# A change to a kernel

A Trainium2 kernel in raw Bass for eight cores. Each change is traced through the code before it is run; then its result is given, and at the end why.

## The inputs

From the reference program:

~~~python
D_MODEL = 1024
BATCH = 1
SEQ = 512
DEPTH = 1
GRID_W = 64
CTX_LEN = 256
N_HEADS = 8
QK_NOPE_DIM = 128
ROPE_DIM = 64
V_HEAD_DIM = 128
QK_HEAD_DIM = QK_NOPE_DIM + ROPE_DIM
Q_LORA_RANK = 256
KV_LORA_RANK = 128
ROPE_BASE = 10000.0
ATTN_SCALE = QK_HEAD_DIM ** -0.5
Q_BLOCK = 128
POOL_WINDOWS = (2, 4, 8, 16)
POOL_GROUPS = 4
POOL_WIDTH = D_MODEL
POOL_GROUP_DIM = POOL_WIDTH // POOL_GROUPS
N_BRANCHES = 2
KV_IN = KV_LORA_RANK + ROPE_DIM
Q_OFF = KV_IN
POOL_OFF = Q_OFF + Q_LORA_RANK
GATE_OFF = POOL_OFF + POOL_WIDTH
IN_WIDTH = GATE_OFF + N_BRANCHES * D_MODEL
PEER_HEADS = 8
N_KEYS = 128
N_EXPERTS = N_KEYS * N_KEYS
PEER_QDIM = 256
PEER_HALF = PEER_QDIM // 2
PEER_TOPK = 16
TOKEN_CHUNK = 128
EPS = 1e-6
kernel_name = "hybrid_mla_pool_peer_dit_block"
_drawn_inputs = setup_inputs
def setup_inputs(seed: int = 0) -> dict:
    key = jax.random.key(seed)
    ks = jax.random.split(key, 22)
    f32 = jnp.float32
    def nrm(k, shape, scale):
        return jax.random.normal(k, shape, f32) * scale
    def gain(k, shape):
        return 1.0 + 0.1 * jax.random.normal(k, shape, f32)
    return {
        "x": nrm(ks[0], (BATCH, SEQ, D_MODEL), 1.0),
        "c": nrm(ks[1], (BATCH, D_MODEL), 1.0),
        "ctx": nrm(ks[2], (BATCH, CTX_LEN, D_MODEL), 1.0),
        "c_ctx": nrm(ks[3], (D_MODEL,), 1.0),
        "w_ada": nrm(ks[4], (DEPTH, D_MODEL, 6 * D_MODEL), 0.5 * D_MODEL ** -0.5),
        "b_ada": nrm(ks[5], (DEPTH, 6 * D_MODEL), 0.01),
        "g_mix_pre": gain(ks[6], (DEPTH, D_MODEL)),
        "g_mix_post": gain(ks[7], (DEPTH, D_MODEL)),
        "g_ffn_pre": gain(ks[8], (DEPTH, D_MODEL)),
        "g_ffn_post": gain(ks[9], (DEPTH, D_MODEL)),
        "w_in": nrm(ks[10], (DEPTH, D_MODEL, IN_WIDTH), D_MODEL ** -0.5),
        "g_q_lora": gain(ks[11], (DEPTH, Q_LORA_RANK)),
        "w_uq": nrm(ks[12], (DEPTH, Q_LORA_RANK, N_HEADS * QK_HEAD_DIM), Q_LORA_RANK ** -0.5),
        "g_kv_lora": gain(ks[13], (DEPTH, KV_LORA_RANK)),
        "w_ukv": nrm(ks[14], (DEPTH, KV_LORA_RANK, N_HEADS * (QK_NOPE_DIM + V_HEAD_DIM)), KV_LORA_RANK ** -0.5),
        "w_pool": nrm(ks[15], (DEPTH, POOL_GROUPS, POOL_GROUP_DIM, POOL_GROUP_DIM), POOL_GROUP_DIM ** -0.5),
        "pool_scale": gain(ks[16], (DEPTH, POOL_WIDTH)),
        "w_out": nrm(ks[17], (DEPTH, D_MODEL, D_MODEL), D_MODEL ** -0.5),
        "peer_wq": nrm(ks[18], (DEPTH, D_MODEL, PEER_HEADS * PEER_QDIM), D_MODEL ** -0.5),
        "peer_keys": nrm(ks[19], (DEPTH, 2, N_KEYS, PEER_HALF), PEER_HALF ** -0.5),
        "peer_u": nrm(ks[20], (DEPTH, N_EXPERTS, D_MODEL), D_MODEL ** -0.5),
        "peer_v": nrm(ks[21], (DEPTH, N_EXPERTS, D_MODEL), D_MODEL ** -0.5),
    }
def setup_inputs(seed=0):
    import zlib
    import numpy as np
    out = dict(_drawn_inputs(seed))
    spreads = {}
    factors = {'g_q_lora': 3.154}
    for name, (base, spread) in spreads.items():
        noise = np.random.default_rng([zlib.crc32(name.encode()), seed]).standard_normal(out[name].shape)
        drawn = base * np.exp(spread * noise) if base else spread * noise
        out[name] = __import__('jax').numpy.asarray(drawn.astype(out[name].dtype))
    for name, factor in factors.items():
        out[name] = (out[name] * factor).astype(out[name].dtype)
    return out
~~~

## The kernel

This version passes the check below. Parts that the changes do not touch are left out, as marked.

~~~python
import concourse.bass as bass
from concourse import mybir
from contextlib import ExitStack
F32 = mybir.dt.float32
U32 = mybir.dt.uint32
ALU = mybir.AluOpType
ACT = mybir.ActivationFunctionType
AX = mybir.AxisListType
CORES = 8
P = 128
D = 1024
KC = D // P
T = 512
C = 256
KEYS = T + C
KT = KEYS // P
LT = T // P
OWN = T // CORES
PAD = 8
SPAN = OWN + 2 * PAD
MINE = slice(PAD, PAD + OWN)
H = 8
LAT = 128
ROPE = 64
KV_W = LAT + ROPE
QDIM = 192
SCALE = float(QDIM) ** -0.5
WINDOWS = (2, 4, 8, 16)
PH = 8
HG = PH // 2
NK = 128
TOPK = 16
SLOTS = HG * TOPK
EPS = 1e-6
CHUNK = 2 * D
QUARTER = P // 4
LOWEST = -3.0e38
COLS = {"b_ada": 48, "g_mix_pre": KC, "g_mix_post": KC, "g_ffn_pre": KC, "g_ffn_post": KC,
        "g_q": 2, "g_kv": 1, "eps": 1, "quarter": 2}
COL_AT = {}
# ... lines 41 to 44 left out
NCOLS = _n
TABLES = {"rot_cos": LT * ROPE // 2, "rot_sin": LT * ROPE, "rot_q": 3 * ROPE // 2}
TAB_AT = {}
# ... lines 48 to 51 left out
NTAB = _n
SAME = {"iota": TOPK, "inv_count": len(WINDOWS) * OWN, "inside": SPAN}
SAME_AT = {}
# ... lines 55 to 58 left out
NSAME = _n
NROWS = P + D // 2 + NSAME
_ORDER = ("ada_mix*8 w_lora w_gate*2 uq*2 ada_rows uk w_gate*2 ada_rows w_gate*2 ada_rows w_gate*2 ada_rows "
          "ada_rows w_poolx*2 ada_rows w_poolx*2 ada_rows uv w_pool ada_rows w_out*2 ada_rows w_out*2 ada_rows*3 wq*8 "
          "ada_rows*4")
def _stream():
    seen, stream = {}, []
    for item in _ORDER.split():
        name, _, n = item.partition("*")
        for _ in range(int(n or 1)):
            stream.append((name, seen.get(name, 0), "dve" if name == "ada_rows" else "pe"))
            seen[name] = seen.get(name, 0) + 1
    return stream
STREAM = _stream()
AT = {(n, i): at for at, (n, i, _) in enumerate(STREAM)}
ROUTE_BEFORE = [0, 4, 16, 32]
AT_ONCE = SLOTS - 6
def _use_count(at):
    return sum(1 for _, _, e in STREAM[:at + 1] if e == STREAM[at][2])
class Steps:
    def __init__(self, eng, sem):
        self.eng, self.sem, self.n = eng, sem, 0
    def add(self, ins):
        ins.then_inc(self.sem, 1)
        self.n = self.n + 1
    def sync(self):
        self.eng.wait_ge(self.sem, self.n)
    def link(self, ins):
        self.add(ins)
        self.sync()
def build(nc, a, out):
    ctx = ExitStack()
    with ctx:
        arena_bytes = nc.sbuf_bytes_remaining // 64 * 64
        ctx.enter_context(nc.sbuf_tensor("arena", [P, arena_bytes // 4], F32))
        base = nc.sbuf_base - arena_bytes
        class Region:
            def __init__(self, at):
                self.at = at
            def __call__(self, name, shape, dt=F32):
                n = 4
                for s in shape[1:]:
                    n *= s
                n = (n + 31) // 32 * 32
                assert self.at + n <= arena_bytes, (name, self.at + n, arena_bytes)
                t = nc.alloc_sbuf_tensor_at(name, list(shape), dt, offset=base + self.at)
                self.at += n
                return t
        sb = Region(0)
        ident = sb("ident", [P, P])
        ones = sb("ones", [P, P])
# ... lines 110 to 149 left out
        EARLY = sb.at
        x_t = sb("x_t", [P, KC, KEYS])
        LATE_END = sb.at
        START = sb.at
        w_kv = sb("w_kv", [P, KC, KV_W])
        w_kva = sb("w_kva", [P, KC, 2, KV_W])
        START_END = sb.at
# ... lines 157 to 159 left out
        x_std = sb("x_std", [P, KEYS])
        mod_row_start = sb.at
        mod_row = [sb(f"mod_row{b}", [P, 2 * P]) for b in range(2)]
        x_rs = sb("x_rs", [P, KT])
# ... lines 164 to 166 left out
        kv_start = sb.at
        kv_sb = sb("kv_sb", [P, KT, KV_W])
        rot_a = sb("rot_a", [P, LT, ROPE])
        rot_b = sb("rot_b", [P, LT, ROPE])
        krd = sb("krd", [P, KT, 2, ROPE])
        kv_end = sb.at
        ckvn = sb("ckvn", [P, KT, LAT])
        ckv_t = sb("ckv_t", [P, KEYS])
        kr_t = sb("kr_t", [P, KEYS])
        cq_tok = sb("cq_tok", [P, P])
        cq_sq = sb("cq_sq", [P, 2, OWN])
        cqn = sb("cqn", [P, 2, OWN])
        qr_swap = sb("qr_swap", [P, H // 2, ROPE])
        qr = sb("qr", [P, 2, P])
        p_t_start = sb.at
        p_t = sb("p_t", [P, KT, H * OWN])
        mrg_tok = sb("mrg_tok", [P, D // 2])
        RING_AT = sb.at
        sb = Region(p_t_start)
        sq_x = [sb(f"sq_x{b}", [P, KEYS]) for b in range(2)]
        same_rows = sb("same_rows", [P, NROWS])
        assert sb.at <= RING_AT
        sb = Region(silu_bc_start)
        qn = sb("qn", [P, H * OWN])
        q_lat = sb("q_lat", [P, H * OWN])
        assert sb.at <= x_std_start
        qn_tok = sb("qn_tok", [P, H // 2 * P])
        qr_tok = sb("qr_tok", [P, H // 2, ROPE])
        assert sb.at <= mod_row_start
        o_lat = Region(mod_row_start)("o_lat", [P, H * OWN])
        sb = Region(START)
        prob = [sb(f"prob{b}", [P, KEYS]) for b in range(4)]
        gates = sb("gates", [P, 2, D // 2])
        mrg = sb("mrg", [P, KC, OWN])
        assert sb.at <= START_END
        sb = Region(kv_start)
# ... lines 203 to 207 left out
        sb = Region(EARLY)
# ... lines 209 to 212 left out
        sb = Region(EARLY)
# ... lines 214 to 235 left out
        sb = Region(RING_AT)
        RING = (arena_bytes - RING_AT) // (4 * CHUNK)
        ring = [sb(f"ring{b}", [P, CHUNK]) for b in range(RING)]
        ps = ctx.enter_context(nc.psum_tensor("ps", [P, 8, 512], F32))
        def bank(n, w=512):
            return ps[:, n, 0:w]
        def banks2(n, w):
            return ps[:, n:n + 2, :].rearrange("p a b -> p (a b)")[:, 0:w]
        def tiles(n, w=OWN):
            return ps[:, n, 0:KC * w].rearrange("p (k t) -> p k t", t=w)
        def col(name, n=0):
            return cols[:, COL_AT[name] + n:COL_AT[name] + n + 1]
        def colv(name):
            return cols[:, COL_AT[name]:COL_AT[name] + COLS[name]]
        def table(name):
            return tab[:, TAB_AT[name]:TAB_AT[name] + TABLES[name]]
        def alike(name):
            return same[:, SAME_AT[name]:SAME_AT[name] + SAME[name]]
        def chunk(name, i, parts):
            w = a[name].shape[2]
            return ring[AT[name, i] % RING][:, 0:w].rearrange("p (a b) -> p a b", a=parts)
        def sem(name):
            return ctx.enter_context(nc.semaphore(name))
        rows_loaded, rows_spread, rows_copied = map(sem, ("rows_loaded", "rows_spread", "rows_copied"))
        silu_cleared, ident_ready, fold_ready = map(sem, ("silu_cleared", "ident_ready", "fold_ready"))
        cond_in, cols_in, table_in, keys_in, kv_w_in = map(
            sem, ("cond_in", "cols_in", "table_in", "keys_in", "kv_w_in"))
        x_in = [sem(f"x_in{i}") for i in range(4)]
        ring_in = [sem(f"ring_in{b}") for b in range(RING)]
        rows_in = [sem(f"rows_in{b}") for b in range(RING)]
        pe_used, dve_used, v_used = sem("pe_used"), sem("dve_used"), sem("v_used")
        dve_step, act_step, pool_step = sem("dve_step"), sem("act_step"), sem("pool_step")
        ones_ready, silu_ready, silu_row_done = map(
            sem, ("ones_ready", "silu_ready", "silu_row_done"))
        silu_spread, silu_row_ready = sem("silu_spread"), sem("silu_row_ready")
        sq_ready, sq_used, x_std_ready, xn_ready = map(sem, ("sq_ready", "sq_used", "x_std_ready", "xn_ready"))
        x_std_turned, w_kva_ready = sem("x_std_turned"), sem("w_kva_ready")
        shift_kv_done, shift_kv_ready = sem("shift_kv_done"), sem("shift_kv_ready")
        x_sum_done, x_part_ready = sem("x_sum_done"), sem("x_part_ready")
        mod_rows_ready, mod_done = sem("mod_rows_ready"), sem("mod_done")
        mod_copied, a_mix_ready, h_ready = map(sem, ("mod_copied", "a_mix_ready", "h_ready"))
        kv_done, kv_copied, kv_std_ready, ckvn_ready, kr_ready = map(
            sem, ("kv_done", "kv_copied", "kv_std_ready", "ckvn_ready", "kr_ready"))
        ckv_turned, kr_turned, ckv_t_ready, kr_t_ready = map(
            sem, ("ckv_turned", "kr_turned", "ckv_t_ready", "kr_t_ready"))
        cq_tok_ready, cq_turned = sem("cq_tok_ready"), sem("cq_turned")
        cq_sq_ready, cq_sum_done, cq_std_ready, cqn_ready = map(
            sem, ("cq_sq_ready", "cq_sum_done", "cq_std_ready", "cqn_ready"))
        qn_tok_ready, qr_tok_ready, q_heads_turned = map(sem, ("qn_tok_ready", "qr_tok_ready", "q_heads_turned"))
        qn_ready, qr_ready, q_lat_ready = sem("qn_ready"), sem("qr_ready"), sem("q_lat_ready")
        s_done, max_ready, exp_ready, prob_ready = map(sem, ("s_done", "max_ready", "exp_ready", "prob_ready"))
        pt_turned, pt_even, pt_odd = sem("pt_turned"), sem("pt_even"), sem("pt_odd")
        o_lat_done, o_lat_ready = sem("o_lat_done"), sem("o_lat_ready")
        h_pool_ready, pool_tok_ready, pool_turned, pooled_ready = map(
            sem, ("h_pool_ready", "pool_tok_ready", "pool_turned", "pooled_ready"))
        gates_ready, gp_ready, mrg_tok_ready, mrg_turned, mrg_ready = map(
            sem, ("gates_ready", "gp_ready", "mrg_tok_ready", "mrg_turned", "mrg_ready"))
        y_tok_ready, y_turned = sem("y_tok_ready"), sem("y_turned")
# ... lines 294 to 307 left out
        NCH = len(STREAM)
        def wait_free(eng, at):
            before = at - RING
            if before < 0:
                return
            if before >= NCH:
                eng.wait_ge(v_used, before - NCH + 1)
            else:
                eng.wait_ge(pe_used if STREAM[before][2] == "pe" else dve_used, _use_count(before))
        def wait_chunk(eng, name, i):
            at = AT[name, i]
            eng.wait_ge(ring_in[at % RING], 16 * (at // RING + 1))
        def wait_used(eng, name, i):
            eng.wait_ge(pe_used, _use_count(AT[name, i]))
        block = ctx.enter_context(nc.Block())
        @block.sync
        def _(sp):
            for at, (name, i, _) in enumerate(STREAM):
                if at < 4:
                    sp.dma_start(x_t[:, 2 * at:2 * at + 2, :].rearrange("p k t -> p (k t)"), a["x_t"][at]).then_inc(x_in[at], 16)
                if at == 1:
                    sp.dma_start(w_kv[:, :, :], a["w_kv"]).then_inc(kv_w_in, 16)
                wait_free(sp, at)
                w = a[name].shape[2]
                sp.dma_start(ring[at % RING][:, 0:w], a[name][i]).then_inc(ring_in[at % RING], 16)
            for n in range(2):
                w = slice(n * D // 4, (n + 1) * D // 4)
                sp.wait_ge(out_ready, n + 1)
                sp.dma_start(out[:, w], x_mid_tok[:, w]).then_inc(out_stored, 16)
            sp.wait_ge(out_stored, 32)
        @block.gpsimd
        def _(pool):
            step = Steps(pool, pool_step)
            g = nc.gpsimd
            g.memset(ones[:, :], 1.0).then_inc(ones_ready, 1)
            pool.wait_ge(ones_ready, 1)
            g.affine_select(ident[:, :], ones[:, :], pattern=[[-1, P]], compare_op=ALU.is_equal, fill=0.0, base=0,
                            channel_multiplier=1).then_inc(ident_ready, 1)
            g.memset(silu[:, :, :], 0.0).then_inc(silu_cleared, 1)
            for i in range(4):
                pool.wait_ge(x_in[i], 16)
            step.link(g.tensor_copy(x_own[:, :, :], x_t[:, :, MINE]))
            pool.wait_ge(rows_copied, 1)
            pool.wait_ge(h_ready, KC)
            pool.wait_ge(kv_done, 1)
            inside = alike("inside").unsqueeze(1).to_broadcast([P, KC, SPAN])
            inv = alike("inv_count").rearrange("p (g t) -> p g t", t=OWN)
            step.link(g.tensor_tensor(h_in[:, :, :], h_own[:, :, :], inside, ALU.mult))
            step.link(g.tensor_tensor(win[0][:, :, 1:SPAN], h_in[:, :, 0:SPAN - 1], h_in[:, :, 1:SPAN], ALU.add))
            lo, hi, sh, cur = 1, SPAN, 1, 0
            for n in range(len(WINDOWS)):
                step.link(g.tensor_tensor(h_pool[:, n, :, :], win[cur][:, :, MINE],
                                          inv[:, n, :].unsqueeze(1).to_broadcast([P, KC, OWN]), ALU.mult))
                g.tensor_tensor(h_pool[:, n, :, :], h_pool[:, n, :, :], h_in[:, :, MINE],
                                ALU.subtract).then_inc(h_pool_ready, 1)
                if n < len(WINDOWS) - 1:
                    nl, nh = lo + sh, hi - sh
                    step.link(g.tensor_tensor(win[1 - cur][:, :, nl:nh], win[cur][:, :, nl - sh:nh - sh],
                                              win[cur][:, :, nl + sh:nh + sh], ALU.add))
                    lo, hi, sh, cur = nl, nh, 2 * sh, 1 - cur
            pool.wait_ge(gates_ready, 2)
            pool.wait_ge(rows_copied, 2)
            g.tensor_tensor(gates[:, 1, :], gates[:, 1, :], scale_row[:, :], ALU.mult).then_inc(gp_ready, 1)
            for s in range(SLOTS):
                at = NCH + s
                if s == SLOTS // 2:
                    pool.wait_ge(gcol_ready, 1)
                    g.tensor_tensor(gcol_diag[:, :, :], ident[:, :].unsqueeze(1).to_broadcast([P, KC, P]),
                                    gcol_ffn[:, :].unsqueeze(2).to_broadcast([P, KC, P]), ALU.mult).then_inc(gdiag_ready, 1)
                if s % 8 == 0:
                    pool.wait_ge(idx_ready, s // 8 + 1)
                wait_free(pool, at)
                if s == SLOTS - 1:
                    break
                g.indirect_dma_start(out=ring[at % RING][:, :], out_offset=None, in_=a["experts"],
                                     in_offset=bass.IndirectOffsetOnAxis(ap=idx[:, s:s + 1], axis=0),
                                     ).then_inc(rows_in[s % RING], 16)
            halves = a["experts"].rearrange("e (t d) -> (e t) d", t=2)
            pool.wait_ge(idx_last_ready, 2)
            for n, rows_of in enumerate((rows_in[s % RING], v_last_in)):
                g.indirect_dma_start(out=ring[at % RING][:, n * D:(n + 1) * D], out_offset=None, in_=halves,
                                     in_offset=bass.IndirectOffsetOnAxis(ap=idx_last[n][:, :], axis=0),
                                     ).then_inc(rows_of, 16)
        @block.scalar
        def _(act):
# ... lines 393 to 397 left out
            act.wait_ge(ones_ready, 1)
            f(spare[:, 0:1], ones[:, 0:1], ACT.Silu)
            act.wait_ge(cond_in, 16)
            act.wait_ge(silu_cleared, 1)
            f(silu[:, :, 0:2], cond[:, :, :], ACT.Silu).then_inc(silu_ready, 1)
            f(spare[:, 1:2], ones[:, 0:1], ACT.Sqrt)
            def square(k):
                act.wait_ge(x_in[k // 2], 16)
                if k >= 2:
                    act.wait_ge(sq_used, k - 1)
                f(sq_x[k % 2][:, :], x_t[:, k, :], ACT.Square).then_inc(sq_ready, 1)
            def mod_copy(k):
                wait_used(act, "ada_mix", k)
                if k >= 2:
                    act.wait_ge(mod_done, k - 1)
                f(mod_row[k % 2][:, :], bank(5 + k % 2, 2 * P), ACT.Copy).then_inc(mod_rows_ready, 1)
            def modulate(k):
                act.wait_ge(xn_ready, 1)
                act.wait_ge(a_mix_ready, k + 1)
                f(h_own[:, k, :], h_own[:, k, :], ACT.Identity, scale=a_mix[:, k, 0:1],
                  bias=modc[:, k, 0, 0:1]).then_inc(h_ready, 1)
            act.wait_ge(rows_spread, 1)
            f(same[:, :], bank(7, NSAME), ACT.Copy).then_inc(rows_copied, 1)
            f(scale_row[:, :], bank(4), ACT.Copy).then_inc(rows_copied, 1)
            square(0)
            square(1)
            act.wait_ge(cols_in, 16)
            for k in range(KC):
                mod_copy(k)
                if k < 3:
                    square(2 * k + 2)
                    square(2 * k + 3)
                if k == 2:
                    act.dma_start(tab[:, :], a["tab"]).then_inc(table_in, 16)
                    act.dma_start(keys[:, :, :], a["keys"]).then_inc(keys_in, 16)
                if k == 3:
                    act.wait_ge(sq_used, KC)
                    f(x_std[:, :], banks2(0, KEYS), ACT.Copy).then_inc(x_part_ready, 1)
                if k == 4:
                    act.wait_ge(x_sum_done, 1)
                    f(x_std[:, :], banks2(0, KEYS), ACT.Sqrt, scale=1.0 / (QUARTER * D),
                      bias=col("eps")).then_inc(x_std_ready, 1)
                if k >= 5:
                    modulate(2 * k - 10)
                    modulate(2 * k - 9)
            modulate(KC - 2)
            modulate(KC - 1)
            act.wait_ge(shift_kv_done, 1)
            for at in (0, QUARTER):
                f(shift_kv[at:at + 1, 0:LAT], ps[at:at + 1, 2, 2 * KV_W:2 * KV_W + LAT], ACT.Copy).then_inc(shift_kv_ready, 1)
                f(shift_kv[at:at + 1, LAT:], ps[at:at + 1, 3, 2 * KV_W:2 * KV_W + ROPE], ACT.Copy).then_inc(shift_kv_ready, 1)
            wait_used(act, "w_lora", 0)
            f(cq_tok[:, :], bank(0, P), ACT.Copy).then_inc(cq_tok_ready, 1)
            act.wait_ge(cq_turned, 1)
            f(cq_sq[:, :, :], bank(1, 2 * OWN).rearrange("p (a t) -> p a t", t=OWN), ACT.Square).then_inc(cq_sq_ready, 1)
            for t in range(KT):
                act.wait_ge(kv_copied, t // 2 + 1)
                step.add(f(prob[0][:, t * LAT:(t + 1) * LAT], kv_sb[:, t, 0:LAT], ACT.Square, accum_out=kv_ss[:, t:t + 1]))
            act.wait_ge(cq_sum_done, 1)
            f(tok_std[:, :], bank(7, OWN), ACT.Sqrt, scale=0.5 / P, bias=col("eps")).then_inc(cq_std_ready, 1)
            step.sync()
            f(kv_std[:, :], kv_ss[:, :], ACT.Sqrt, scale=1.0 / LAT, bias=col("eps")).then_inc(kv_std_ready, 1)
            act.wait_ge(ckv_turned, 1)
            f(ckv_t[:, :], banks2(2, KEYS), ACT.Copy).then_inc(ckv_t_ready, 1)
            wait_used(act, "uq", 1)
            f(qn_tok[:, :], bank(0), ACT.Copy).then_inc(qn_tok_ready, 1)
            act.wait_ge(q_heads_turned, 1)
            f(qn[:, :], bank(2), ACT.Copy).then_inc(qn_ready, 1)
            def prob_exp(qt):
                act.wait_ge(max_ready, qt + 1)
                f(prob[qt][:, :], banks2(2 * (qt % 2), KEYS), ACT.Exp, bias=nmax[:, qt:qt + 1],
                  accum_out=rsum[:, qt:qt + 1]).then_inc(exp_ready, 1)
            def pt_copy(qt):
                act.wait_ge(pt_turned, qt + 1)
                f(p_t[:, :, qt * P:(qt + 1) * P], banks2(4, KEYS).rearrange("p (k q) -> p k q", q=P),
                  ACT.Copy).then_inc(pt_even, 1)
            prob_exp(0)
            prob_exp(1)
# ... lines 476 to 482 left out
            wait_used(act, "w_poolx", 3)
            f(pool_tok[:, :], bank(6), ACT.Copy).then_inc(pool_tok_ready, 1)
            act.wait_ge(pool_turned, 1)
            f(pooled[:, :, :], tiles(7), ACT.Copy).then_inc(pooled_ready, 1)
            act.wait_ge(mrg_turned, 1)
            f(mrg[:, :, :], tiles(3), ACT.Copy).then_inc(mrg_ready, 1)
            wait_used(act, "w_out", 3)
            f(y_tok[:, :], bank(4), ACT.Copy).then_inc(y_tok_ready, 1)
            act.wait_ge(y_turned, 1)
            f(y_sq[:, :, :], tiles(5), ACT.Square).then_inc(y_sq_ready, 1)
            act.wait_ge(y_sum_done, 1)
            f(tok_std[:, :], bank(6, OWN), ACT.Sqrt, scale=1.0 / D, bias=col("eps")).then_inc(y_std_ready, 1)
            act.wait_ge(x_mid_ready, 1)
            f(y_sq[:, :, :], x_mid[:, :, :], ACT.Square).then_inc(xm_sq_ready, 1)
            act.wait_ge(xm_sum_done, 1)
            f(tok_std[:, :], bank(7, OWN), ACT.Sqrt, scale=1.0 / D, bias=col("eps")).then_inc(xm_std_ready, 1)
            def route_copies(hg):
                wait_used(act, "wq", 2 * hg + 1)
                f(q_tok[hg % 2][:, :, :], bank(2 + hg % 2, 2 * P).rearrange("p (a t) -> p a t", t=P),
                  ACT.Copy).then_inc(q_tok_ready, 1)
                act.wait_ge(q_turned, hg + 1)
                f(q_t[hg % 2][:, :, :], bank(4 + hg % 2, 2 * P).rearrange("p (a t) -> p a t", t=P),
                  ACT.Copy).then_inc(q_t_ready, 1)
                act.wait_ge(sc_done, hg + 1)
                f(s_sb[hg][:, :, :], bank(6 + hg % 2, 2 * NK).rearrange("p (a n) -> p a n", n=NK),
                  ACT.Copy).then_inc(sc_copied, 1)
            def gate_e(hg):
                act.wait_ge(logits_ready, hg + 1)
                f(gate[:, hg, :], gate[:, hg, :], ACT.Exp, accum_out=gsum[:, hg:hg + 1]).then_inc(gate_exp, 1)
            route_copies(0)
            act.wait_ge(hf_turned, 1)
            f(hf_tok[:, :], banks2(0, D), ACT.Copy).then_inc(hf_tok_ready, 1)
            route_copies(1)
            route_copies(2)
            route_copies(3)
            for s in range(SLOTS):
# ... lines 519 to 522 left out
                if s == SLOTS - 8:
                    act.wait_ge(final_rows_done, 1)
                    f(x_mid_tok[:, :], bank(4), ACT.Copy).then_inc(final_rows_ready, 1)
                    f(gcol_row[:, :], bank(5), ACT.Copy).then_inc(final_rows_ready, 1)
            f(spare[:, 2:3], col("eps"), ACT.Sqrt)
            act.wait_ge(v_used, SLOTS)
            f(y_sq.rearrange("p k t -> p (k t)"), bank(2), ACT.Square, accum_out=o_ss[:, :]).then_inc(o_sq_ready, 1)
            act.wait_ge(o_sum_done, 1)
            f(o_std[:, :], bank(3, 1), ACT.Sqrt, scale=1.0 / D, bias=col("eps")).then_inc(o_std_ready, 1)
        @block.vector
        def _(dve):
# ... lines 534 to 536 left out
            def per_token(t):
                return t.unsqueeze(1).to_broadcast([P, KC, OWN])
            def per_feature(t):
                return t.unsqueeze(2).to_broadcast([P, KC, OWN])
            dve.wait_ge(silu_ready, 1)
            v.tensor_copy(silu_bc[:, :, :], silu[:, :, 0:1].to_broadcast([P, KC, P])).then_inc(silu_spread, 1)
            dve.wait_ge(ident_ready, 1)
            for n in range(2):
                v.tensor_tensor(fold[:, n * OWN:(n + 1) * OWN], ident[:, 0:OWN], ident[:, OWN:2 * OWN],
                                ALU.add).then_inc(fold_ready, 1)
            dve.wait_ge(silu_row_done, 1)
            v.tensor_copy(silu_row[:, :], banks2(2, D)).then_inc(silu_row_ready, 1)
            dve.wait_ge(cols_in, 16)
            for k in range(KC):
                dve.wait_ge(mod_done, k + 1)
                both = bada[:, 0:2 * KC].rearrange("p (w k) -> p w k", w=2)[:, :, k:k + 1].to_broadcast([P, 2, 2])
                v.tensor_tensor(modc[:, k, :, :], ps[:, 7, 0:4].rearrange("p (w s) -> p w s", w=2),
                                both, ALU.add).then_inc(mod_copied, 1)
                dve.wait_ge(mod_copied, k + 1)
                v.tensor_scalar(a_mix[:, k, :], modc[:, k, 1, :], 1.0, col("g_mix_pre", k),
                                ALU.add, ALU.mult).then_inc(a_mix_ready, 1)
                dve.wait_ge(a_mix_ready, k + 1)
                dve.wait_ge(kv_w_in, 16)
                for s in range(2):
                    v.tensor_scalar(w_kva[:, k, s, :], w_kv[:, k, :], a_mix[:, k, s:s + 1], None,
                                    ALU.mult).then_inc(w_kva_ready, 1)
                if k == 4:
                    dve.wait_ge(x_std_ready, 1)
                    step.link(v.reciprocal(own_rs[:, :], x_std[:, 0:SPAN]))
                    dve.wait_ge(x_std_turned, 1)
                    step.add(v.reciprocal(x_rs[:, :], ps[:, 1, C:C + KT]))
                    v.tensor_tensor(h_own[:, :, :], x_t[:, :, 0:SPAN], own_rs[:, :].unsqueeze(1).to_broadcast([P, KC, SPAN]),
                                    ALU.mult).then_inc(xn_ready, 1)
            step.link(v.tensor_scalar(gq_scaled[:, :], colv("g_q"), SCALE, None, ALU.mult))
            def mod_rows(i):
                if i == 0:
                    dve.wait_ge(silu_row_ready, 1)
                wait_chunk(dve, "ada_rows", i)
                rows = chunk("ada_rows", i, 2)
                for n in range(2):
                    m = 2 * i + n
                    ins = v.scalar_tensor_tensor(out=rows[:, n, :], in0=rows[:, n, :], scalar=1.0, in1=silu_row[:, :],
                                                 op0=ALU.mult, op1=ALU.mult, accum_out=modf_raw[:, m:m + 1])
                    if n == 0:
                        step.add(ins)
                    else:
                        ins.then_inc(dve_used, 1)
            def mod_vector(n):
                dve.wait_ge(dve_used, 4 * n + 4)
                step.sync()
                at = slice(n * KC, (n + 1) * KC)
                step.link(v.tensor_tensor(modf[:, at], modf_raw[:, at], bada[:, (2 + n) * KC:(3 + n) * KC], ALU.add))
                return modf[:, at]
            dve.wait_ge(kv_done, 1)
            for n in range(KT // 2):
                v.tensor_tensor(kv_sb[:, 2 * n:2 * n + 2, :], bank(2 + n, 2 * KV_W).rearrange("p (a w) -> p a w", w=KV_W),
                                x_rs[:, 2 * n:2 * n + 2].unsqueeze(2).to_broadcast([P, 2, KV_W]),
                                ALU.mult).then_inc(kv_copied, 1)
            dve.wait_ge(kv_copied, KT // 2)
            dve.wait_ge(table_in, 16)
            cos = table("rot_cos").rearrange("p (t a f) -> p t a f", a=2, f=ROPE // 4)
            sin = table("rot_sin").rearrange("p (t r) -> p t r", r=ROPE)
            def pairs(t):
                return t.rearrange("p t (a h f) -> p t a h f", a=2, h=2)
# ... lines 601 to 607 left out
            dve.wait_ge(kv_std_ready, 1)
            step.link(v.reciprocal(kv_rs[:, :], kv_std[:, :]))
            v.tensor_tensor(ckvn[:, :, :], kv_sb[:, :, 0:LAT], kv_rs[:, :].unsqueeze(2).to_broadcast([P, KT, LAT]),
                            ALU.mult).then_inc(ckvn_ready, 1)
# ... lines 612 to 619 left out
            dve.wait_ge(kr_turned, 1)
            v.tensor_copy(kr_t[:, :], banks2(4, KEYS)).then_inc(kr_t_ready, 1)
            mod_rows(0)
            wait_used(dve, "uq", 1)
# ... lines 624 to 636 left out
            wait_used(dve, "uk", 0)
            v.tensor_scalar(q_lat[:, :], bank(0), col("g_kv"), None, ALU.mult).then_inc(q_lat_ready, 1)
            def row_max(qt):
                dve.wait_ge(s_done, qt // 2 + 1)
                v.tensor_reduce(nmax[:, qt:qt + 1], banks2(2 * (qt % 2), KEYS), AX.X, ALU.max,
                                negate=True).then_inc(max_ready, 1)
            def norm_rows(qt):
                dve.wait_ge(exp_ready, qt + 1)
                step.link(v.reciprocal(rinv[:, qt:qt + 1], rsum[:, qt:qt + 1]))
                v.tensor_scalar(prob[qt][:, :], prob[qt][:, :], rinv[:, qt:qt + 1], None, ALU.mult).then_inc(prob_ready, 1)
            def pt_copy(qt):
                dve.wait_ge(pt_turned, qt + 1)
                v.tensor_copy(p_t[:, :, qt * P:(qt + 1) * P],
                              banks2(4, KEYS).rearrange("p (k q) -> p k q", q=P)).then_inc(pt_odd, 1)
            row_max(0)
            row_max(1)
# ... lines 653 to 663 left out
            dve.wait_ge(o_lat_done, 1)
            v.tensor_scalar(o_lat[:, :], bank(0), col("g_kv"), None, ALU.mult).then_inc(o_lat_ready, 1)
            for i in range(4, 7):
                mod_rows(i)
# ... lines 668 to 748 left out
            def gate_norm(hg):
                dve.wait_ge(gate_exp, hg + 1)
                step.link(v.reciprocal(grec[:, hg:hg + 1], gsum[:, hg:hg + 1]))
                step.link(v.tensor_scalar(gate[:, hg, :], gate[:, hg, :], grec[:, hg:hg + 1], None, ALU.mult))
            def expert_dot(s):
                dve.wait_ge(rows_in[s % RING], 16 * (s // RING + 1))
                u = ring[(NCH + s) % RING][:, 0:D]
                v.scalar_tensor_tensor(out=u, in0=u, scalar=1.0, in1=hf_tok[:, :], op0=ALU.mult, op1=ALU.mult,
                                       accum_out=dot[:, s:s + 1]).then_inc(dot_ready, 1)
            def expert_weight(s):
                dve.wait_ge(gelu_ready, s + 1)
                if s >= 4:
                    dve.wait_ge(v_used, s - 3)
                v.tensor_scalar(diag[s % 4][:, :], fold[:, 0:OWN], gel[:, s:s + 1], gate[:, s // TOPK, s % TOPK:s % TOPK + 1],
                                ALU.mult, ALU.mult).then_inc(diag_ready, 1)
# ... lines 764 to 787 left out
            dve.wait_ge(o_std_ready, 1)
            step.link(v.reciprocal(o_rs[:, :], o_std[:, :]))
            for n in range(2):
                w = slice(n * D // 4, (n + 1) * D // 4)
                v.scalar_tensor_tensor(out=x_mid_tok[:, w], in0=gcol_row[:, w], scalar=o_rs[:, :], in1=x_mid_tok[:, w],
                                       op0=ALU.mult, op1=ALU.add).then_inc(out_ready, 1)
        @block.tensor
        def _(pe):
            mm = nc.tensor.matmul
            def products(dst, weights, moving, n=KC):
                for k in range(n):
                    ins = mm(dst, weights(k), moving(k), start=(k == 0), stop=(k == n - 1))
                return ins
            def token_sums(dst, sq):
                return products(dst, lambda k: ones[:, :], lambda k: sq[:, k, :])
            def square_sums(k):
                pe.wait_ge(sq_ready, k + 1)
                q = slice((k % 4) * QUARTER, (k % 4 + 1) * QUARTER)
                mm(ps[q, 0, :], ones[:, q], sq_x[k % 2][:, 0:T], start=(k < 4), stop=(k >= 4), tile_position=(0, q.start))
                mm(ps[q, 1, 0:C], ones[:, q], sq_x[k % 2][:, T:KEYS], start=(k < 4), stop=(k >= 4),
                   tile_position=(0, q.start)).then_inc(sq_used, 1)
            def square_totals():
                pe.wait_ge(x_part_ready, 1)
                mm(bank(0), ones[:, :], x_std[:, 0:T], start=True, stop=True)
                mm(bank(1, C), ones[:, :], x_std[:, T:KEYS], start=True, stop=True).then_inc(x_sum_done, 1)
            def turn_x_std():
                pe.wait_ge(x_std_ready, 1)
                for t in range(KT):
                    ins = mm(ps[:, 1, C + t:C + t + 1], x_std[0:1, t * P:(t + 1) * P], ones[0:1, 0:1], start=True, stop=True)
                ins.then_inc(x_std_turned, 1)
            def mix_mod(k):
                wait_chunk(pe, "ada_mix", k)
                if k >= 2:
                    pe.wait_ge(mod_rows_ready, k - 1)
                w = chunk("ada_mix", k, KC)
                for j in range(KC):
                    q = slice((j % 4) * QUARTER, (j % 4 + 1) * QUARTER)
                    ins = mm(ps[q, 5 + k % 2, 0:2 * P], silu[:, j, :], w[:, j, :], start=(j < 4), stop=(j >= 4),
                             tile_position=(0, q.start))
                ins.then_inc(pe_used, 1)
            def mix_mod_turn(k):
                pe.wait_ge(mod_rows_ready, k + 1)
                if k >= 1:
                    pe.wait_ge(mod_copied, k)
                for n in range(2):
                    ins = mm(ps[:, 7, 2 * n:2 * n + 2], mod_row[k % 2][:, n * P:(n + 1) * P], colv("quarter"),
                             start=True, stop=True)
                ins.then_inc(mod_done, 1)
            def kv_product(k):
                pe.wait_ge(w_kva_ready, 2 * k + 2)
                for t in range(KT):
                    mm(ps[:, 2 + t // 2, (t % 2) * KV_W:(t % 2 + 1) * KV_W], x_t[:, k, t * P:(t + 1) * P],
                       w_kva[:, k, int(t >= LT), :], start=(k == 0 and t % 2 == 0), stop=False, skip_group_check=True)
                for s, at in enumerate((0, QUARTER)):
                    for bank_n, w in ((2, slice(0, LAT)), (3, slice(LAT, KV_W))):
                        ins = mm(ps[at:at + 1, bank_n, 2 * KV_W:2 * KV_W + w.stop - w.start], modc[:, k, 0, s:s + 1],
                                 w_kv[:, k, w], start=False, stop=False, skip_group_check=True, tile_position=(0, at))
                return ins
            def kv_shift():
                pe.wait_ge(shift_kv_ready, 4)
                for t in range(KT):
                    at = 0 if t < LT else QUARTER
                    ins = mm(ps[:, 2 + t // 2, (t % 2) * KV_W:(t % 2 + 1) * KV_W], x_std[at:at + 1, t * P:(t + 1) * P],
                             shift_kv[at:at + 1, :], start=False, stop=True, skip_group_check=True, tile_position=(at, 0))
                return ins
            pe.wait_ge(ones_ready, 1)
            pe.wait_ge(rows_loaded, 16)
            mm(bank(7, NSAME), ones[0:1, :], same_rows[0:1, P + D // 2:], start=True, stop=True)
            mm(bank(4), same_rows[0:2, 0:P], same_rows[0:2, P:P + D // 2], start=True, stop=True).then_inc(rows_spread, 1)
            pe.wait_ge(silu_spread, 1)
            pe.wait_ge(ident_ready, 1)
            for k in range(KC):
                ins = mm(ps[:, 2 + k // 4, (k % 4) * P:(k % 4 + 1) * P], silu_bc[:, k, :], ident[:, :], start=True, stop=True)
            ins.then_inc(silu_row_done, 1)
            square_sums(0)
            square_sums(1)
            pe.wait_ge(silu_ready, 1)
            pe.wait_ge(cols_in, 16)
            pe.wait_ge(rows_copied, 2)
            for k in range(KC):
                mix_mod(k)
                if k == 2:
                    pe.wait_ge(silu_row_ready, 1)
                if k >= 2:
                    kv_product(k - 2)
                mix_mod_turn(k)
                if k < 3:
                    square_sums(2 * k + 2)
                    square_sums(2 * k + 3)
                if k == 3:
                    square_totals()
                if k == 4:
                    turn_x_std()
            kv_product(KC - 2)
            kv_product(KC - 1).then_inc(shift_kv_done, 1)
            def project(name, i, bank_n, at, tokens):
                wait_chunk(pe, name, i)
                w = chunk(name, i, KC)
                for k in range(KC):
                    for half in range(2):
                        ins = mm(ps[half * OWN:(half + 1) * OWN, bank_n, at:at + P], tokens(k), w[:, k, half * P:(half + 1) * P],
                                 start=(k == 0), stop=(k == KC - 1), tile_position=(0, half * OWN))
                ins.then_inc(pe_used, 1)
            def turn_tiles(dst, src, n):
                for i in range(n):
                    ins = nc.tensor.transpose(dst[:, i * P:(i + 1) * P], src[:, i * P:(i + 1) * P], ident[:, :])
                return ins
            def own(k):
                return h_own[:, k, MINE]
            def pool_tiles(i):
                pe.wait_ge(h_pool_ready, i + 1)
                project("w_poolx", i, 6, i * P, lambda k: h_pool[:, i, k, :])
            def gate_tiles(i):
                project("w_gate", i, 6 + i // 4, (i % 4) * P, own)
            pe.wait_ge(h_ready, KC)
            project("w_lora", 0, 0, 0, own)
            kv_shift().then_inc(kv_done, 1)
            pe.wait_ge(cq_tok_ready, 1)
            turn_tiles(bank(1, P), cq_tok, 1).then_inc(cq_turned, 1)
            gate_tiles(0)
            pe.wait_ge(cq_sq_ready, 1)
            products(bank(7, OWN), lambda k: ones[:, :], lambda k: cq_sq[:, k, :], 2).then_inc(cq_sum_done, 1)
            gate_tiles(1)
            pe.wait_ge(ckvn_ready, 1)
            for t in range(KT):
                ins = nc.tensor.transpose(banks2(2, KEYS)[:, t * P:(t + 1) * P], ckvn[:, t, :], ident[:, :])
            ins.then_inc(ckv_turned, 1)
            pe.wait_ge(kr_ready, 4)
            for t in range(KT):
                ins = nc.tensor.transpose(banks2(4, KEYS)[:, t * P:(t + 1) * P],
                                          krd[:, t, :, :].rearrange("p a r -> p (a r)"), ident[:, :])
            ins.then_inc(kr_turned, 1)
# ... lines 920 to 922 left out
            w_half = H // 2 * QDIM
            for b, ws in ((0, slice(0, H // 2 * P)), (1, slice(H // 2 * P, w_half))):
                for k in range(2):
                    for half in range(2):
# ... lines 927 to 946 left out
                def parts(qt):
                    return [(bank(2 * (qt % 2) + b, ks.stop - ks.start), ks) for b, ks in ((0, slice(0, T)), (1, slice(T, KEYS)))]
# ... lines 949 to 957 left out
            def turn(qt):
                pe.wait_ge(prob_ready, qt + 1)
                if qt >= 1:
                    pe.wait_ge(pt_odd if qt % 2 == 0 else pt_even, (qt + 1) // 2)
                for t in range(KT):
                    ins = nc.tensor.transpose(banks2(4, KEYS)[:, t * P:(t + 1) * P], prob[qt][:, t * P:(t + 1) * P], ident[:, :])
                ins.then_inc(pt_turned, 1)
# ... lines 965 to 981 left out
            pe.wait_ge(pt_odd, 2)
            products(bank(0), lambda t: ckvn[:, t, :], lambda t: p_t[:, t, :], KT).then_inc(o_lat_done, 1)
            pe.wait_ge(gates_ready, 1)
            for i in range(4):
# ... lines 986 to 1015 left out
            pe.wait_ge(xm_part_ready, 1)
            mm(bank(7, OWN), ones[:, :], xm_part[:, :], start=True, stop=True).then_inc(xm_sum_done, 1)
            pe.wait_ge(keys_in, 16)
            pe.wait_ge(hf_ready, 2)
# ... lines 1020 to 1059 left out
            pe.wait_ge(o_sq_ready, 1)
            mm(bank(3, 1), fold[:, :], o_ss[:, :], start=True, stop=True).then_inc(o_sum_done, 1)
def _order(core):
    import numpy as np
    lo, hi = core * OWN - PAD, (core + 1) * OWN + PAD
    span = [t % T for t in range(lo, hi)]
    rest = [t for t in range(T) if t not in set(span)]
    inside = np.array([0 <= t < T for t in range(lo, hi)], np.float32)
    return np.array(span + rest), inside
def _tables(core):
# ... lines 1070 to 1080 left out
    tabs = {
        "rot_cos": cos.reshape(LT, P, ROPE // 2).transpose(1, 0, 2).reshape(P, -1),
        "rot_sin": sin.reshape(LT, P, ROPE).transpose(1, 0, 2).reshape(P, -1),
        "rot_q": np.tile(np.concatenate([cos[MINE], sin[MINE]], axis=1), (2, 1)),
# ... lines 1085 to 1091 left out
    def chunks(w):
        n = w.shape[1] // 256
        return w.reshape(KC, P, n, 256).transpose(2, 1, 0, 3).reshape(n, P, KC * 256)
    def vec(t):
        return t.reshape(-1, P).T
# ... lines 1097 to 1125 left out
    scale = pool_scale[0].reshape(4, 2, P).transpose(1, 0, 2).reshape(2, D // 2)
    own = []
    for core in range(CORES):
# ... lines 1129 to 1135 left out
def kernel(**inputs):
# ... lines 1137 to 1144 left out
    for name, w in maps[0].items():
        aps[name[3:]] = nc.dram_tensor(name, w.shape, _mybir.dt.from_np(w.dtype), kind="ExternalInput").ap()
    out = nc.dram_tensor("out_0", (P, D // 2), _mybir.dt.float32, kind="ExternalOutput").ap()
# ... lines 1148 to 1152 left out
~~~

## The check

Each version is built for the chip and then run in the instruction-level simulator with its race detector on. The run must end, and the outputs must be finite and agree with the reference within bounds. A version can fail by a data race, a semaphore race, a deadlock, NaN or inf, wrong values, a read of memory that it has not written, or a refusal by the build. The simulator fills memory that was never written with NaN and refuses most reads of bytes that still belong to an earlier tile.

## Change 1, to the kernel above

~~~diff
--- before.py
+++ after.py
@@ -71,6 +71,7 @@
     return stream
 STREAM = _stream()
 AT = {(n, i): at for at, (n, i, _) in enumerate(STREAM)}
+X_BEFORE = [1, 2, 4, 6]
 ROUTE_BEFORE = [0, 4, 16, 32]
 AT_ONCE = SLOTS - 6
 def _use_count(at):
@@ -184,6 +185,7 @@
         RING_AT = sb.at
         sb = Region(p_t_start)
         sq_x = [sb(f"sq_x{b}", [P, KEYS]) for b in range(2)]
+        sq_all = sb("sq_all", [P, KEYS])
         same_rows = sb("same_rows", [P, NROWS])
         assert sb.at <= RING_AT
         sb = Region(silu_bc_start)
@@ -268,10 +270,11 @@
         ones_ready, silu_ready, silu_row_done = map(
             sem, ("ones_ready", "silu_ready", "silu_row_done"))
         silu_spread, silu_row_ready = sem("silu_spread"), sem("silu_row_ready")
-        sq_ready, sq_used, x_std_ready, xn_ready = map(sem, ("sq_ready", "sq_used", "x_std_ready", "xn_ready"))
+        sq_ready, sq_added, x_std_ready, xn_ready = map(sem, ("sq_ready", "sq_added", "x_std_ready", "xn_ready"))
+        x_rs_ready = sem("x_rs_ready")
         x_std_turned, w_kva_ready = sem("x_std_turned"), sem("w_kva_ready")
         shift_kv_done, shift_kv_ready = sem("shift_kv_done"), sem("shift_kv_ready")
-        x_sum_done, x_part_ready = sem("x_sum_done"), sem("x_part_ready")
+        x_sum_done = sem("x_sum_done")
         mod_rows_ready, mod_done = sem("mod_rows_ready"), sem("mod_done")
         mod_copied, a_mix_ready, h_ready = map(sem, ("mod_copied", "a_mix_ready", "h_ready"))
         kv_done, kv_copied, kv_std_ready, ckvn_ready, kr_ready = map(
@@ -323,10 +326,11 @@
         @block.sync
         def _(sp):
             for at, (name, i, _) in enumerate(STREAM):
-                if at < 4:
-                    sp.dma_start(x_t[:, 2 * at:2 * at + 2, :].rearrange("p k t -> p (k t)"), a["x_t"][at]).then_inc(x_in[at], 16)
                 if at == 1:
                     sp.dma_start(w_kv[:, :, :], a["w_kv"]).then_inc(kv_w_in, 16)
+                if at in X_BEFORE:
+                    b = X_BEFORE.index(at)
+                    sp.dma_start(x_t[:, 2 * b:2 * b + 2, :].rearrange("p k t -> p (k t)"), a["x_t"][b]).then_inc(x_in[b], 16)
                 wait_free(sp, at)
                 w = a[name].shape[2]
                 sp.dma_start(ring[at % RING][:, 0:w], a[name][i]).then_inc(ring_in[at % RING], 16)
@@ -404,7 +408,7 @@
             def square(k):
                 act.wait_ge(x_in[k // 2], 16)
                 if k >= 2:
-                    act.wait_ge(sq_used, k - 1)
+                    act.wait_ge(sq_added, max(k - 1, 2))
                 f(sq_x[k % 2][:, :], x_t[:, k, :], ACT.Square).then_inc(sq_ready, 1)
             def mod_copy(k):
                 wait_used(act, "ada_mix", k)
@@ -419,29 +423,21 @@
             act.wait_ge(rows_spread, 1)
             f(same[:, :], bank(7, NSAME), ACT.Copy).then_inc(rows_copied, 1)
             f(scale_row[:, :], bank(4), ACT.Copy).then_inc(rows_copied, 1)
-            square(0)
-            square(1)
             act.wait_ge(cols_in, 16)
             for k in range(KC):
                 mod_copy(k)
-                if k < 3:
-                    square(2 * k + 2)
-                    square(2 * k + 3)
                 if k == 2:
                     act.dma_start(tab[:, :], a["tab"]).then_inc(table_in, 16)
                     act.dma_start(keys[:, :, :], a["keys"]).then_inc(keys_in, 16)
-                if k == 3:
-                    act.wait_ge(sq_used, KC)
-                    f(x_std[:, :], banks2(0, KEYS), ACT.Copy).then_inc(x_part_ready, 1)
-                if k == 4:
+                if k + 1 in X_BEFORE:
+                    b = X_BEFORE.index(k + 1)
+                    square(2 * b)
+                    square(2 * b + 1)
+                if k == KC - 2:
                     act.wait_ge(x_sum_done, 1)
-                    f(x_std[:, :], banks2(0, KEYS), ACT.Sqrt, scale=1.0 / (QUARTER * D),
-                      bias=col("eps")).then_inc(x_std_ready, 1)
-                if k >= 5:
-                    modulate(2 * k - 10)
-                    modulate(2 * k - 9)
-            modulate(KC - 2)
-            modulate(KC - 1)
+                    f(x_std[:, :], banks2(0, KEYS), ACT.Sqrt, scale=1.0 / D, bias=col("eps")).then_inc(x_std_ready, 1)
+            for k in range(KC):
+                modulate(k)
             act.wait_ge(shift_kv_done, 1)
             for at in (0, QUARTER):
                 f(shift_kv[at:at + 1, 0:LAT], ps[at:at + 1, 2, 2 * KV_W:2 * KV_W + LAT], ACT.Copy).then_inc(shift_kv_ready, 1)
@@ -546,6 +542,13 @@
                                 ALU.add).then_inc(fold_ready, 1)
             dve.wait_ge(silu_row_done, 1)
             v.tensor_copy(silu_row[:, :], banks2(2, D)).then_inc(silu_row_ready, 1)
+            def add_squares(k):
+                dve.wait_ge(sq_ready, k + 1)
+                if k == 1:
+                    v.tensor_tensor(sq_all[:, :], sq_x[0][:, :], sq_x[1][:, :], ALU.add).then_inc(sq_added, 2)
+                else:
+                    dve.wait_ge(sq_added, k)
+                    v.tensor_tensor(sq_all[:, :], sq_all[:, :], sq_x[k % 2][:, :], ALU.add).then_inc(sq_added, 1)
             dve.wait_ge(cols_in, 16)
             for k in range(KC):
                 dve.wait_ge(mod_done, k + 1)
@@ -560,13 +563,18 @@
                 for s in range(2):
                     v.tensor_scalar(w_kva[:, k, s, :], w_kv[:, k, :], a_mix[:, k, s:s + 1], None,
                                     ALU.mult).then_inc(w_kva_ready, 1)
-                if k == 4:
+                if k + 1 in X_BEFORE:
+                    b = X_BEFORE.index(k + 1)
+                    if b:
+                        add_squares(2 * b)
+                    add_squares(2 * b + 1)
+                if k == KC - 2:
                     dve.wait_ge(x_std_ready, 1)
                     step.link(v.reciprocal(own_rs[:, :], x_std[:, 0:SPAN]))
-                    dve.wait_ge(x_std_turned, 1)
-                    step.add(v.reciprocal(x_rs[:, :], ps[:, 1, C:C + KT]))
                     v.tensor_tensor(h_own[:, :, :], x_t[:, :, 0:SPAN], own_rs[:, :].unsqueeze(1).to_broadcast([P, KC, SPAN]),
                                     ALU.mult).then_inc(xn_ready, 1)
+            dve.wait_ge(x_std_turned, 1)
+            v.reciprocal(x_rs[:, :], ps[:, 1, C:C + KT]).then_inc(x_rs_ready, 1)
             step.link(v.tensor_scalar(gq_scaled[:, :], colv("g_q"), SCALE, None, ALU.mult))
             def mod_rows(i):
                 if i == 0:
@@ -587,6 +595,7 @@
                 at = slice(n * KC, (n + 1) * KC)
                 step.link(v.tensor_tensor(modf[:, at], modf_raw[:, at], bada[:, (2 + n) * KC:(3 + n) * KC], ALU.add))
                 return modf[:, at]
+            dve.wait_ge(x_rs_ready, 1)
             dve.wait_ge(kv_done, 1)
             for n in range(KT // 2):
                 v.tensor_tensor(kv_sb[:, 2 * n:2 * n + 2, :], bank(2 + n, 2 * KV_W).rearrange("p (a w) -> p a w", w=KV_W),
@@ -800,16 +809,10 @@
                 return ins
             def token_sums(dst, sq):
                 return products(dst, lambda k: ones[:, :], lambda k: sq[:, k, :])
-            def square_sums(k):
-                pe.wait_ge(sq_ready, k + 1)
-                q = slice((k % 4) * QUARTER, (k % 4 + 1) * QUARTER)
-                mm(ps[q, 0, :], ones[:, q], sq_x[k % 2][:, 0:T], start=(k < 4), stop=(k >= 4), tile_position=(0, q.start))
-                mm(ps[q, 1, 0:C], ones[:, q], sq_x[k % 2][:, T:KEYS], start=(k < 4), stop=(k >= 4),
-                   tile_position=(0, q.start)).then_inc(sq_used, 1)
             def square_totals():
-                pe.wait_ge(x_part_ready, 1)
-                mm(bank(0), ones[:, :], x_std[:, 0:T], start=True, stop=True)
-                mm(bank(1, C), ones[:, :], x_std[:, T:KEYS], start=True, stop=True).then_inc(x_sum_done, 1)
+                pe.wait_ge(sq_added, KC)
+                mm(bank(0), ones[:, :], sq_all[:, 0:T], start=True, stop=True)
+                mm(bank(1, C), ones[:, :], sq_all[:, T:KEYS], start=True, stop=True).then_inc(x_sum_done, 1)
             def turn_x_std():
                 pe.wait_ge(x_std_ready, 1)
                 for t in range(KT):
@@ -859,26 +862,22 @@
             for k in range(KC):
                 ins = mm(ps[:, 2 + k // 4, (k % 4) * P:(k % 4 + 1) * P], silu_bc[:, k, :], ident[:, :], start=True, stop=True)
             ins.then_inc(silu_row_done, 1)
-            square_sums(0)
-            square_sums(1)
             pe.wait_ge(silu_ready, 1)
             pe.wait_ge(cols_in, 16)
             pe.wait_ge(rows_copied, 2)
             for k in range(KC):
                 mix_mod(k)
-                if k == 2:
+                if k == KC - 2:
+                    square_totals()
+                if k == KC - 1:
+                    turn_x_std()
+                if k == 1:
                     pe.wait_ge(silu_row_ready, 1)
-                if k >= 2:
-                    kv_product(k - 2)
+                if k >= 1:
+                    if k % 2:
+                        pe.wait_ge(x_in[k // 2], 16)
+                    kv_product(k - 1)
                 mix_mod_turn(k)
-                if k < 3:
-                    square_sums(2 * k + 2)
-                    square_sums(2 * k + 3)
-                if k == 3:
-                    square_totals()
-                if k == 4:
-                    turn_x_std()
-            kv_product(KC - 2)
             kv_product(KC - 1).then_inc(shift_kv_done, 1)
             def project(name, i, bank_n, at, tokens):
                 wait_chunk(pe, name, i)
@@ -903,6 +902,7 @@
             project("w_lora", 0, 0, 0, own)
             kv_shift().then_inc(kv_done, 1)
             pe.wait_ge(cq_tok_ready, 1)
+            pe.wait_ge(x_rs_ready, 1)
             turn_tiles(bank(1, P), cq_tok, 1).then_inc(cq_turned, 1)
             gate_tiles(0)
             pe.wait_ge(cq_sq_ready, 1)
~~~

### Trace

1. Hunks in order.
- `X_BEFORE = [1, 2, 4, 6]` is a new constant.
- `sq_all` [128, 768] is placed after `sq_x`, which shifts `same_rows`.
- Semaphores: `sq_used` and `x_part_ready` go; `sq_added` and `x_rs_ready` come.
- SP: the four x_t loads move to ring positions 1, 2, 4 and 6.
- ACT: squares move to k = 0, 1, 3, 5; the Sqrt moves to k = 6 with scale 1/D; modulates follow the loop.
- DVE: `add_squares` is new; own_rs and h_own move to k = 6; x_rs moves behind the loop.
- PE: `square_sums` is removed; totals come from `sq_all` at k = 6 into banks 0 and 1; the turn is at k = 7; kv products lag by one; new waits on `x_in` and `x_rs_ready`.

2. Space. From `p_t_start`, two `sq_x` take 2 × 3072 = 6144 bytes and `sq_all` ends at 9216. NSAME = 16 + 256 + 80 = 352, so NROWS = 128 + 512 + 352 = 992, or 3968 bytes, ending at 13184. `p_t` is 6 × 512 × 4 = 12288 and `mrg_tok` adds 2048, so RING_AT is at 14336. The assert holds, and RING is unchanged.

3. Does the shifted `same_rows` collide with `mrg_tok` (12288 to 14336)? `same_rows` is last read by the two matmuls before `rows_spread`. ACT waits on it, and everything up to the merge hangs on `rows_copied` and `h_ready`. `mrg_tok` is written far later, so the overlap is ordered. `p_t` over `sq_all`: the PE read is followed by `x_sum_done`, then `x_std_ready`, which DVE awaits. The p_t copies wait on `pt_turned`, which depends on probabilities derived from these. Ordered.

4. Counts of `sq_added`. `add_squares(1)` waits `sq_ready >= 2`, reads both squares and adds 2, giving 2. k = 2 waits `sq_added >= 2`, giving 3; k = 3 waits 3, giving 4; k = 7 waits 7, giving 8 = KC. With b = 0, `if b:` skips k = 0, so nothing is counted twice. Each read-modify-write of `sq_all` therefore waits for the previous one, as the DVE DRAIN warning in the Trainium skill's page "VectorE: DVE Perf Modes" demands.

5. Is `then_inc(sq_added, 2)` legal on a compute instruction? The Trainium skill's overview lists compute semaphores as incremented by 1, without saying that another amount is refused. All increments are from DVE in order, and no wait asks for 1, so there is no ambiguous wait. Some risk with the builder remains, but no printed line shows a refusal.

6. Reuse of `sq_x`. square(2) waits max(1, 2) = 2, so add 1 has read buffer 0. square(3) waits 2, and add 1 has read buffer 1 too. square(4) waits 3, after add 2; square(7) waits 6, after add 5. Each overwrite follows the last reader.

7. Can the loops block? k = 0: PE does mix_mod(0) and waits at the turn for ACT's mod_copy(0), which comes before the squares. ACT then does squares 0 and 1 after `x_in[0]`; DVE passes `mod_done >= 1`, makes w_kva and adds. k = 1: square(2) needs DVE's k = 0 add, which needs only squares 0 and 1. k = 3: square(4) waits 3 and square(5) waits 4, both met by DVE k = 1. k = 5: square(6) waits 5 and square(7) waits 6, met by DVE k = 3. No cycle there.

8. k = 6 and 7. PE at k = 6 waits `sq_added >= 8`, from DVE k = 5, which needs `mod_done >= 6` (turn(5), already issued) and the ACT k = 5 squares. kv_product(5) needs `w_kva_ready >= 12`, also DVE k = 5. mix_mod_turn(6) needs mod_copy(6), placed before ACT's `x_sum_done` wait. DVE k = 6 makes w_kva 14 before waiting on `x_std_ready`. PE k = 7 mix_mod(7) waits `mod_rows_ready >= 6`, then turn_x_std waits for the Sqrt, then kv_product(6) finds 14. ACT mod_copy(7) needs `pe_used` and `mod_done >= 6`. DVE k = 7 gives 16 for kv_product(7). Every wait has an earlier independent source.

9. SP side. x_t[3] is issued after wait_free(5) and before chunk 6. Even with a small RING, that wait needs only an earlier ada_mix chunk used, and PE needs `x_in[3]` only at k = 7 while ACT needs it at k = 5 after mod_copy(5). `w_kv` still precedes chunk 1.

10. Does an early kv product read x_t before it lands? Trips: k = 1 waits `x_in[0]`, then products 0 and 1 read tiles 0 and 1; k = 3 waits `x_in[1]` for 2 and 3; k = 5 waits `x_in[2]`; k = 7 waits `x_in[3]` for 6 and the trailing 7. Full 16 each. DVE's h_own read of x_t hangs on all eight squares, each behind its own `x_in`, through `x_sum_done` and `x_std_ready`.

11. Banks 2 and 3 held silu_row's source. The wait `silu_row_ready` moved to k == 1 ahead of kv_product(0), so DVE's read is done. Bank 4's scale rows are covered by `rows_copied >= 2`. Starts at t = 0, 2, 4 for k = 0 clear all quadrants of each bank; the shift rows then find clear bits at columns 384 onward and overwrite. The sequence inside the function is unchanged.

12. Banks 0 and 1. No engine touches them before square_totals. ACT reads bank 0 and columns 0 to 255 of bank 1, then `x_std_ready` lets PE write columns 256 to 261. DVE reads these after `x_std_turned`. Could PE's w_lora project hit that read? It writes bank 0 only. The cq turn writes bank 1, after `pe.wait_ge(x_rs_ready, 1)`, and ACT reads bank 1 only after `cq_turned`. This closes the bank conflict that the later x_rs read might have opened. Bank 0's reuse waits for `h_ready`, issued by ACT behind its Sqrt.

13. Same-engine use of x_rs: `dve.wait_ge(x_rs_ready, 1)` precedes the kv_sb products. own_rs is still linked before h_own. `step` stays consistent since `step.add` went with its count.

14. Values. `sq_all` holds the sum over eight tiles of the squares per partition; ones of 128 × 128 sum 128 partitions, giving D terms once. The old form duplicated each partial 32 times, hence QUARTER. Scale 1/D with eps gives the same deviation on every partition, including rows 0 and 32 that kv_shift reads. modulate(0..7) each wait `a_mix_ready >= k + 1` and `xn_ready`, with `h_ready` reaching 8.

15. Operands. Adds take two SBUF inputs starting at partition 0, so the quadrant hazard does not arise; fp32 matmuls of 512 and 256 columns fit one bank. The removed `sq_used` and `x_part_ready` have no printed waits left.

16. Weighing. The riskiest new access is DVE's late read of bank 1 for x_rs against the PE transpose into bank 1, closed by `pe.wait_ge(x_rs_ready, 1)`. The early kv products are closed by `pe.wait_ge(x_in[k // 2], 16)`. The increment of 2 is the only residual doubt. The forecast is a pass.

Verdict before the run: it passes the check (chance of passing: 88 in 100).

### Result

The version passed the check. It also gave the right result on a Trainium2 chip.

## Why change 1 passed

A near version failed with a data race:

~~~text
PsumBankConflict: PSUM bank conflict (core 0): PE WRITE(ps) and the earlier DVE READ(ps) both use PSUM bank 1, partitions 0-31, and nothing orders them: the earlier instruction is DVE instruction #46 and engine PE is only synchronized with DVE instructions through #45.
Prior Instruction I-1018 : DVE Reciprocal wait:S[x_std_turned]>=1 out=[dt.float32@x_rs_101_set:[[6, 128], [1, 6]]] in=[dt.float32@ps_set+768:[[4096, 128], [1, 6]]]  update:S[dve_step]++1
[cut]
~~~

From that version to this one:

~~~diff
--- before.py
+++ after.py
@@ -272,4 +272,5 @@
         silu_spread, silu_row_ready = sem("silu_spread"), sem("silu_row_ready")
         sq_ready, sq_added, x_std_ready, xn_ready = map(sem, ("sq_ready", "sq_added", "x_std_ready", "xn_ready"))
+        x_rs_ready = sem("x_rs_ready")
         x_std_turned, w_kva_ready = sem("x_std_turned"), sem("w_kva_ready")
         shift_kv_done, shift_kv_ready = sem("shift_kv_done"), sem("shift_kv_ready")
@@ -574,5 +575,5 @@
                                     ALU.mult).then_inc(xn_ready, 1)
             dve.wait_ge(x_std_turned, 1)
-            step.add(v.reciprocal(x_rs[:, :], ps[:, 1, C:C + KT]))
+            v.reciprocal(x_rs[:, :], ps[:, 1, C:C + KT]).then_inc(x_rs_ready, 1)
             step.link(v.tensor_scalar(gq_scaled[:, :], colv("g_q"), SCALE, None, ALU.mult))
             def mod_rows(i):
@@ -595,4 +596,5 @@
                 step.link(v.tensor_tensor(modf[:, at], modf_raw[:, at], bada[:, (2 + n) * KC:(3 + n) * KC], ALU.add))
                 return modf[:, at]
+            dve.wait_ge(x_rs_ready, 1)
             dve.wait_ge(kv_done, 1)
             for n in range(KT // 2):
@@ -901,4 +903,5 @@
             kv_shift().then_inc(kv_done, 1)
             pe.wait_ge(cq_tok_ready, 1)
+            pe.wait_ge(x_rs_ready, 1)
             turn_tiles(bank(1, P), cq_tok, 1).then_inc(cq_turned, 1)
             gate_tiles(0)
~~~

The easiest place to break is PSUM bank 1. The change moves the reciprocal that reads `ps[:, 1, C:C + KT]` behind the DVE loop, so it is no longer ahead of the multiply that raises `xn_ready`. In the kernel before the change that multiply followed the read on the same in-order engine, and `xn_ready`, then `h_ready`, carried the order to PE. After the move, PE's `h_ready` wait says nothing about the read.

In the near version the reciprocal raises only `dve_step`, which no printed PE line awaits. The message names DVE instruction #46, the Reciprocal at `ps_set+768` (bank 1, column 256), and says that PE is synchronized only through #45. Counting the printed DVE instructions gives 1 + 2 + 1 + 32 + 7 + 2 = 45 before it, so #45 is the last `w_kva` multiply, covered by `w_kva_ready`. The PE write is likely the transpose `turn_tiles(bank(1, P), cq_tok, 1)`; the message does not name it.

This version attaches `x_rs_ready` to the reciprocal, and PE runs `pe.wait_ge(x_rs_ready, 1)` before that transpose. The rule comes from the message and the Trainium skill's PSUM page: two engines on one bank and quadrant must be ordered, even at different columns.

The trace in hindsight. The forecast was right. Step 12 decided it: it asked whether PE could write bank 1 during the late read and closed that with `pe.wait_ge(x_rs_ready, 1)`, the line whose absence the near version's run reports. The recounts agree: `sq_added` ends at 8, the square waits are met, `same_rows` ends at 13184 below 14336, and the kv waits run up to 16. The pass settles step 5's open doubt: the build and simulator accept `then_inc(sq_added, 2)` from DVE, and the separate chip run gave the right result with it. Steps 3 and 12 lean partly on left-out lines for later uses of the buffers and banks.

To carry over. When a PSUM read is moved later on its engine, check whether it now stands behind the instruction whose semaphore ordered it before the next write of that bank by another engine; if so, that semaphore no longer covers the read, and it needs another order before that write, such as its own increment, or that of a later compute instruction on its engine, and a wait for it by the writing engine.
